# A change to a kernel

A Trainium2 kernel in Tile for eight cores. Each change is traced through the code before it is run; then its result is given, and at the end why.

## The inputs

From the reference program:

~~~python
D_MODEL = 1024
BATCH = 1
SEQ = 256
DEPTH = 1
RET_HEADS = 8
RET_QK_DIM = 64
RET_V_DIM = 128
RET_CHUNK = 128
ROPE_BASE = 10000.0
MOBA_HEADS = 8
MOBA_HEAD_DIM = 64
MOBA_BLOCK = 256
MOBA_TOPK = 3
MOBA_Q_CHUNK = 32
REL_BUCKETS = 32
REL_MAX_DIST = 2048
PEER_HEADS = 8
PEER_N_KEYS = 128
PEER_N_EXPERTS = PEER_N_KEYS * PEER_N_KEYS
PEER_QUERY_DIM = 256
PEER_TOPK = 16
PEER_TOKEN_CHUNK = 128
NORM_EPS = 1e-6
NEG_INF = -1e30
RET_QK_W = RET_HEADS * RET_QK_DIM
RET_V_W = RET_HEADS * RET_V_DIM
MOBA_W = MOBA_HEADS * MOBA_HEAD_DIM
IN_SIZES = (RET_QK_W, RET_QK_W, RET_V_W, RET_V_W, MOBA_W, MOBA_W, MOBA_W, D_MODEL, D_MODEL)
IN_WIDTH = sum(IN_SIZES)
kernel_name = "hybrid_retention_moba_peer_layer"
_drawn_inputs = setup_float32
def setup_float32(seed: int = 0) -> dict:
    key = jax.random.key(0)
    ks = jax.random.split(key, 14)
    f32 = jnp.float32
    nrm = lambda k, shape, scale: jax.random.normal(k, shape, f32) * scale
    return {
        "x": nrm(ks[0], (BATCH, SEQ, D_MODEL), 1.0),
        "mix_norm_g": 1.0 + nrm(ks[1], (DEPTH, D_MODEL), 0.1),
        "w_in": nrm(ks[2], (DEPTH, D_MODEL, IN_WIDTH), D_MODEL ** -0.5),
        "ret_w_branch": nrm(ks[3], (DEPTH, RET_V_W, D_MODEL), RET_V_W ** -0.5),
        "moba_q_gain": 1.0 + nrm(ks[4], (DEPTH, MOBA_HEAD_DIM), 0.1),
        "moba_k_gain": 1.0 + nrm(ks[5], (DEPTH, MOBA_HEAD_DIM), 0.1),
        "moba_w_branch": nrm(ks[6], (DEPTH, MOBA_W, D_MODEL), MOBA_W ** -0.5),
        "rel_bias": nrm(ks[7], (REL_BUCKETS, MOBA_HEADS), 0.5),
        "w_out": nrm(ks[8], (DEPTH, D_MODEL, D_MODEL), D_MODEL ** -0.5),
        "ffn_norm_g": 1.0 + nrm(ks[9], (DEPTH, D_MODEL), 0.1),
        "peer_w_q": nrm(ks[10], (DEPTH, D_MODEL, PEER_HEADS * PEER_QUERY_DIM), D_MODEL ** -0.5),
        "peer_sub_keys": nrm(ks[11], (DEPTH, PEER_HEADS, 2, PEER_N_KEYS, PEER_QUERY_DIM // 2), (PEER_QUERY_DIM // 2) ** -0.5),
        "peer_u": nrm(ks[12], (DEPTH, PEER_N_EXPERTS, D_MODEL), D_MODEL ** -0.5),
        "peer_v": nrm(ks[13], (DEPTH, PEER_N_EXPERTS, D_MODEL), D_MODEL ** -0.5),
    }
def setup_float32(seed=0):
    import zlib
    import numpy as np
    out = dict(_drawn_inputs(seed))
    spreads = {}
    factors = {'moba_q_gain': 6.11,
     'moba_k_gain': 5.314,
     'ffn_norm_g': 8.0,
     'peer_w_q': 3.923,
     'peer_sub_keys': 3.931,
     'peer_u': 4.33,
     'peer_v': 3.913}
    for name, (base, spread) in spreads.items():
        noise = np.random.default_rng([zlib.crc32(name.encode()), seed]).standard_normal(out[name].shape)
        drawn = base * np.exp(spread * noise) if base else spread * noise
        out[name] = __import__('jax').numpy.asarray(drawn.astype(out[name].dtype))
    for name, factor in factors.items():
        out[name] = (out[name] * factor).astype(out[name].dtype)
    return out
def setup_inputs():
    return {k: jnp.asarray(v).astype(jnp.bfloat16) for k, v in setup_float32(0).items()}
~~~

## The kernel

This version passes the check below. Lines that stand in the diff are not repeated here, as marked.

~~~python
import math
import numpy as np
import ml_dtypes
import concourse.bass as bass
import concourse.tile as tile
from concourse import mybir
DT = mybir.dt
BF, F16, F32, U32, I32 = DT.bfloat16, DT.float16, DT.float32, DT.uint32, DT.int32
AF = mybir.ActivationFunctionType
OP = mybir.AluOpType
AX = mybir.AxisListType
ALL = ("core_a", "core_b", "hbm")
GROUPS = [list(range(8))]
EPS = 1e-6
NEG = -1e30
def input_shard_spec():
    return {
        "ret_w_branch": (None, None, ALL),
        "moba_w_branch": (None, None, ALL),
        "rel_bias": (None, ALL),
        "w_out": (None, None, ALL),
        "peer_w_q": (None, None, ALL),
        "peer_sub_keys": (None, ALL, None, None, None),
        "peer_u": (None, ALL, None),
        "peer_v": (None, ALL, None),
    }
def _tables():
    bf = ml_dtypes.bfloat16
    half = 32
    inv = np.float32(10000.0) ** (-np.arange(half, dtype=np.float32) / np.float32(half))
    ang = np.arange(256, dtype=np.float32)[:, None] * inv[None, :].astype(np.float32)
    c, s = np.cos(ang), np.sin(ang)
    rope = np.stack([np.concatenate([c, c], 1), np.concatenate([-s, s], 1)], 1)
    rope = rope.reshape(2, 128, 2, 64).transpose(1, 0, 2, 3)
    lg = np.log1p(-np.exp2(-5.0 - np.arange(8, dtype=np.float64)))
    rel = np.arange(256)[None, :] - np.arange(256)[:, None]
    dec = np.where(rel >= 0, np.exp(np.maximum(rel, 0)[None] * lg[:, None, None]), 0.0)
    dec = np.concatenate([dec[:, :128, :], dec[:, 128:, 128:]], 2) / 8
    n = np.arange(256)
    nf = np.maximum(n, 1).astype(np.float32)
    large = 16 + (np.log(nf / np.float32(16)) / np.float32(math.log(2048 / 16)) * np.float32(16)).astype(np.int32)
    bucket = np.where(n < 16, n, np.minimum(large, 31))
    oh = np.zeros((33, 384), np.float32)
    for m in range(384):
        if m <= 255:
            oh[bucket[255 - m], m] = 1
# ... lines 47 to 53 stand in the diff
        oh=oh.astype(bf),
# ... lines 55 to 61 stand in the diff
    nc = tc.nc
    out = outs[0]
    tab = {k: nc.inline_tensor(v, name="tab_" + k) for k, v in _tables().items()}
    pid = nc.partition_id()
    ET = mybir.EngineType
    with (
        tc.sbuf_pool(name="big", bufs=1) as big,
        tc.sbuf_pool(name="wk", bufs=2) as wk,
        tc.sbuf_pool(name="ub", bufs=4) as ub,
        tc.psum_pool(name="tp", bufs=2) as tp,
        tc.psum_pool(name="mm", bufs=4) as mm,
        tc.psum_pool(name="pa", bufs=2) as pa,
        tc.tile_pool(name="dr", bufs=1, space=bass.MemoryType.DRAM) as dr,
        tc.manual_schedule(engines={ET.PE, ET.DVE, ET.Activation, ET.SP}),
    ):
        v, a, g, pe = nc.vector, nc.scalar, nc.gpsimd, nc.tensor
        def B(name, shape, dtype, tag=None):
            return big.tile(shape, dtype, name=name, tag=tag or name)
        def MM(name, shape=(128, 512), dtype=F32):
# ... lines 81 to 147 stand in the diff
        g.memset(ones32[:], 1.0)
        onesb = B("onesb", [128, 1], BF)
        g.memset(onesb[:], 1.0)
        nhalf = B("nhalf", [128, 2], F32)
        g.memset(nhalf[:], -0.5)
        def prsqrt(ap, add):
            g.tensor_scalar(ap, ap, add, None, OP.add)
            g.tensor_tensor(ap, ap, nhalf[:], OP.pow)
        ss = B("ss", [128, 2], F32)
# ... lines 157 to 211 stand in the diff
            for c in range(2):
# ... lines 213 to 244 stand in the diff
        for t in range(2):
            r3 = rqv[:, t, 0:128].rearrange("p (c d) -> p c d", c=2)
            v.tensor_tensor(m1[:, t], r3, rope[:, t, 0:1, :].to_broadcast([128, 2, 64]), OP.mult)
            for h in range(2):
# ... lines 249 to 257 stand in the diff
            ps = MM("psS")
# ... lines 259 to 266 stand in the diff
            nm = wk.tile([128, 1], F32, name="nm")
            v.tensor_reduce(nm[:], psS[t][:, 0:n], AX.X, OP.max, negate=True)
            z = wk.tile([128, 1], F32, name="z")
# ... lines 270 to 285 stand in the diff
            p16 = wk.tile([128, 256], F16, name="p16")
            v.tensor_scalar(p16[:, 0:n], p32s[t][:, 0:n], zs[t][:], None, OP.mult)
            p16s.append(p16)
        rs16 = B("rs16", [128, 384], F16)
        v.tensor_tensor(rs16[:], psr[:, 0:384], dec[:], OP.mult)
        pT = B("pT", [128, 3, 128], F16)
        ptp = TP("ptp", [128, 3, 128], F16)
# ... lines 293 to 318 stand in the diff
        on = B("on", [128, 2, 128], F32)
        for t in range(2):
            v.tensor_scalar(on[:, t, :], pso[t][:, 0:128], mvar[:, t, 0:1], mvar[:, t, 1:2], OP.subtract, OP.mult)
# ... lines 322 to 327 stand in the diff
            cc.remote_dma_broadcast_einops(gath_a[:], atT[:], remote_sem=cc.sems[0], repeat="R p f -> S p R f")
            cc.remote_dma_broadcast_einops(gath_r[:], grT[:], remote_sem=cc.sems[1], repeat="R p f -> S p R f")
            cc.wait_inc(cc.sems[0], 16, acquire=[gath_a[:]])
# ... lines 331 to 340 stand in the diff
        gho = B("gho", [128, 1], F32)
        pxo = TP("pxo", [128, 256], BF)
# ... lines 343 to 384 stand in the diff
        for r in range(8):
            pe.matmul(psy[:, 0:256], wr[:, r, :], gath_r[:, r, :], start=(r == 0), stop=(r == 7))
        mb_ = B("mb_", [128, 256], F32)
        ma_ = B("ma_", [128, 256], F32)
        m16 = B("m16", [128, 256], F16)
        v.scalar_tensor_tensor(mb_[:], tg[:, 1, :], 1.0, psz[:, 0:256], OP.add, OP.mult)
        v.scalar_tensor_tensor(ma_[:], tg[:, 0, :], 1.0, psy[:, 0:256], OP.add, OP.mult)
        v.tensor_tensor(m16[:], ma_[:], mb_[:], OP.add)
        gath_m = B("gath_m", [128, 8, 256], F16, "t4a")
# ... lines 394 to 400 stand in the diff
        x2 = B("x2", [128, 256], F32)
        x2h = B("x2h", [128, 256], F16)
        sq = B("sq", [128, 256], BF)
        pay = B("pay", [128, 260], DT.uint16)
        payf = pay[:, 0:256].bitcast(F16)
        v.scalar_tensor_tensor(x2[:], px[:, 0:256], 0.5, xoT[:], OP.mult, OP.add)
        a.activation(sq[:], x2[:], AF.Square, scale=1.0 / 32)
        v.scalar_tensor_tensor(payf, px[:, 0:256], gho[:], xog[:], OP.mult, OP.add)
# ... lines 409 to 431 stand in the diff
        prb2 = TP("prb2", [128, 256], F32)
        for t in range(2):
            pe.matmul(prb2[:, t * 128:(t + 1) * 128], ones32[:], diag2[:, t, :], start=True, stop=True)
# ... lines 435 to 440 stand in the diff
        def topk_a(t):
            ps = psc[t]
            top = wk.tile([128, 2, 16], F32, name="top")
            tix = wk.tile([128, 2, 16], U32, name="tix")
            tif = wk.tile([128, 2, 16], F32, name="tif")
            srs = [wk.tile([128, 128], F32, name="sr%d" % c) for c in range(2)]
            sc = [ps[:, c * 128:(c + 1) * 128] for c in range(2)]
            for c in range(2):
                v.max(top[:, c, 0:8], sc[c])
            for c in range(2):
# ... lines 451 to 456 stand in the diff
            for c in range(2):
# ... lines 458 to 463 stand in the diff
            pos = wk.tile([128, 16], U32, name="pos")
            v.max(fin[:, 0:8], cf)
            v.match_replace(cr[:], fin[:, 0:8], cf, -3e38)
            v.max(fin[:, 8:16], cr[:])
            dlt = wk.tile([128, 16], F32, name="dlt")
            th2 = wk.tile([128, 16], F32, name="th2")
# ... lines 470 to 482 stand in the diff
            v.reciprocal(ex[:], ex[:])
            v.scalar_tensor_tensor(ex[:], th2[:], 1.0, ex[:], OP.add, OP.mult, accum_out=z[:])
            v.reciprocal(z[:], z[:])
            v.tensor_scalar(pk[:, 2, :], ex[:], z[:], None, OP.mult)
            ab = wk.tile([128, 2, 16], U32, name="ab")
            abf = wk.tile([128, 2, 16], F32, name="abf")
            v.tensor_scalar(ab[:, 0, :], pos[:], 4, None, OP.logical_shift_right)
            v.tensor_scalar(ab[:, 1, :], pos[:], 15, None, OP.bitwise_and)
            v.tensor_copy(abf[:], ab[:])
            for c in range(2):
                eq = wk.tile([128, 16, 16], F32, name="eq")
                v.tensor_tensor(eq[:], abf[:, c, :, None].to_broadcast([128, 16, 16]),
                                iof[:, None, :].to_broadcast([128, 16, 16]), OP.is_equal)
                v.tensor_tensor(eq[:], eq[:], tif[:, c, None, :].to_broadcast([128, 16, 16]), OP.mult)
# ... lines 497 to 503 stand in the diff
                   pti[0:16, 0:384].rearrange("k (q s t) -> k q s t", q=3, s=8))
            with tc.collective(replica_groups=GROUPS, shared_outs=[idx[t][:].rearrange("p q t -> p (q t)")], sems=1, stream="e3%d" % t) as cc:
                cc.remote_dma_broadcast_einops(idx[t][:].rearrange("p q t -> p (q t)"), idxT[t][:].rearrange("k s q t -> k (s q t)"),
                                               remote_sem=cc.sems[0], rearrange="R k (S f) -> S (R k) f")
                cc.wait_inc(cc.sems[0], 16, acquire=[idx[t][:].rearrange("p q t -> p (q t)")])
        AT = B("AT", [128, 16, 256], F16, "t16")
        def uphase(j0, j1):
            for j in range(j0, j1):
                ps = MM("psu")
                for k in range(8):
                    pe.matmul(ps[:, 0:256], uT[:, k, j * 128:(j + 1) * 128], h2[:, k, :], start=(k == 0), stop=(k == 7))
                a.activation(AT[:, j, :], ps[:, 0:256], AF.Gelu)
        P1 = [B("P1%d" % t, [128, 128, 16], F16, "xg%d" % t) for t in range(2)]
        P2 = [B("P2%d" % t, [128, 128, 16], F16, ("x_sb", "wqT")[t]) for t in range(2)]
# ... lines 518 to 538 stand in the diff
                cc.wait_inc(cc.sems[0], 16, acquire=[o_])
        def hphase(t):
            for j in range(0, 16, 4):
                v.tensor_tensor(HT[t][:, j:j + 4, :].rearrange("p j (r t) -> p j r t", r=8),
                                AT[:, j:j + 4, t * 128:(t + 1) * 128].rearrange("p j (r t) -> p j r t", r=8),
                                grx[t][:, :, j:j + 4, :].rearrange("p r j t -> p j r t"), OP.mult)
        vv = v_sb[:].rearrange("p j (s h c) -> p j h s c", s=8, h=2)
        accs = {}
        def vphase(t, h):
            ac = pa.tile([128, 512], F32, name="ac", tag="pa")
            for j in range(16):
                pe.matmul(ac[:].rearrange("p (s c) -> p s c", s=8), HT[t][:, j, :], vv[:, j, h], start=(j == 0), stop=(j == 15))
            part = wk.tile([128, 512], BF, name="part")
            a.copy(part[:, 0:256], ac[:, 0:256])
            v.tensor_copy(part[:, 256:512], ac[:, 256:512])
            ri = wk.tile([128, 8, 64], BF, name="ri")
            with tc.collective(replica_groups=GROUPS, shared_outs=[ri[:]], sems=1, stream="e5%d%d" % (t, h)) as cc:
                cc.remote_dma_broadcast_einops(ri[:], part[:], remote_sem=cc.sems[0], rearrange="R p (S c) -> S p R c")
                cc.wait_inc(cc.sems[0], 16, acquire=[ri[:]])
            accs[t, h] = ri
        def tail(t, h):
            ri = accs[t, h]
            ps = MM("prd", (128, 64))
            pe.matmul(ps[:], x2h[:, t * 128:(t + 1) * 128], id16[:, h * 64:(h + 1) * 64], start=True, stop=False)
            for r in range(8):
                pe.matmul(ps[:], ident, ri[:, r, :], start=False, stop=(r == 7))
            red = wk.tile([128, 64], BF, name="red")
            v.tensor_copy(red[:], ps[:])
            fo = wk.tile([128, 8, 64], BF, name="fo")
            with tc.collective(replica_groups=GROUPS, shared_outs=[fo[:]], sems=1, stream="e6%d%d" % (t, h)) as cc:
# ... lines 569 to 592 stand in the diff
        vphase(1, 0)
        tail(0, 1)
        vphase(1, 1)
        tail(1, 0)
        tail(1, 1)
~~~

## The check

Each version is built for the chip and then run in the instruction-level simulator with its race detector on. The run must end, and the outputs must be finite and agree with the reference within bounds. A version can fail by a data race, a semaphore race, a deadlock, NaN or inf, wrong values, a read of memory that it has not written, or a refusal by the build. The simulator fills memory that was never written with NaN and refuses most reads of bytes that still belong to an earlier tile. Tile gives a tile its slot at its first write; tiles of one tag take their slots in the order in which the code first writes them, while other ready work may be reordered; a deadlock over slots is found when the kernel is built.

## Change 1, to the kernel above

~~~diff
--- before.py
+++ after.py
@@ -47,7 +47,6 @@
         else:
             oh[32, m] = 1
     eye = np.eye(128, dtype=np.float32)
-    io = np.tile(np.arange(128, dtype=np.float32)[None, :, None], (128, 1, 16))
     return dict(
         rope=np.ascontiguousarray(rope.astype(np.float16)),
         dec=dec.astype(np.float16),
@@ -55,7 +54,7 @@
         eye32=eye,
         eyes=np.stack([eye, eye[::-1]], 1).astype(bf),
         eye16=np.stack([eye, eye / 8], 1).astype(np.float16),
-        iot=io.astype(np.float16),
+        io16=np.tile(np.arange(128, dtype=np.float32), (128, 1)).astype(np.float16),
         iof=np.tile(np.arange(16, dtype=np.float32), (128, 1)),
     )
 def kernel(tc, ins, outs):
@@ -81,67 +80,64 @@
             return mm.tile(list(shape), dtype, name=name, tag="mm")
         def TP(name, shape, dtype):
             return tp.tile(list(shape), dtype, name=name, tag="tp")
-        eyes = B("eyes", [128, 2, 128], BF)
-        a.dma_start(eyes[:], tab["eyes"][:])
+        wrm = B("wrm", [128, 2], F32)
+        v.memset(wrm[:], 0.0)
+        a.activation(wrm[:, 1:2], wrm[:, 0:1], AF.Exp)
         x_sb = B("x_sb", [128, 2, 1024], BF)
         xv = ins["x"][0].rearrange("(a p) d -> p a d", p=128)
-        for t in range(2):
-            nc.sync.dma_start(x_sb[:, t, :], xv[:, t, :])
+        eyes = B("eyes", [128, 2, 128], BF)
+        oh = B("oh", [33, 384], BF)
         grow = B("grow", [11, 128], BF)
         v.memset(grow[:], 0.0)
-        a.dma_start(grow[0:8, :], ins["mix_norm_g"][0].rearrange("(k p) -> k p", p=128))
-        a.dma_start(grow[8:9, :], ins["ffn_norm_g"][:, bass.ds(pid * 128, 128)])
-        a.dma_start(grow[9:10, 0:64], ins["moba_q_gain"][:])
-        a.dma_start(grow[10:11, 0:64], ins["moba_k_gain"][:])
         rb = B("rb", [33, 1], BF)
         v.memset(rb[32:33, :], NEG)
-        a.dma_start(rb[0:32, :], ins["rel_bias"][:])
-        oh = B("oh", [33, 384], BF)
+        nc.sync.dma_start(x_sb[:, 0, :], xv[:, 0, :])
+        a.dma_start(eyes[:], tab["eyes"][:])
+        nc.sync.dma_start(x_sb[:, 1, :], xv[:, 1, :])
+        g.dma_start(grow[0:8, :], ins["mix_norm_g"][0].rearrange("(k p) -> k p", p=128))
+        g.dma_start(rb[0:32, :], ins["rel_bias"][:])
         a.dma_start(oh[:], tab["oh"][:])
+        g.dma_start(grow[8:9, :], ins["ffn_norm_g"][:, bass.ds(pid * 128, 128)])
+        g.dma_start(grow[9:10, 0:64], ins["moba_q_gain"][:])
+        g.dma_start(grow[10:11, 0:64], ins["moba_k_gain"][:])
         w_in = ins["w_in"][0].rearrange("(k p) n -> p k n", p=128)
         w_sb = B("w_sb", [128, 8, 832], BF, "t16")
         segs = [(3072, 64, 0), (3584, 64, 64), (4096, 64, 128), (0, 64, 192), (512, 64, 256),
                 (1024, 128, 320), (2048, 128, 448), (4608, 128, 576), (5632, 128, 704)]
-        for src, wd, dst in segs[:5]:
-            nc.sync.dma_start(w_sb[:, :, dst:dst + wd], w_in[:, :, bass.ds(pid * wd + src, wd)])
+        def load_w(lo, hi):
+            for src, wd, dst in segs[lo:hi]:
+                nc.sync.dma_start(w_sb[:, :, dst:dst + wd], w_in[:, :, bass.ds(pid * wd + src, wd)])
+        load_w(0, 5)
+        w16 = B("w16", [1, 384], BF)
+        wdram = dr.tile([1, 384], BF, name="wdram")
+        hank = B("hank", [128, 256], BF)
         eye32 = B("eye32", [128, 128], F32)
-        nc.sync.dma_start(eye32[:], tab["eye32"][:])
         rope = B("rope", [128, 2, 2, 64], F16)
-        nc.sync.dma_start(rope[:], tab["rope"][:])
         eye16 = B("eye16", [128, 2, 128], F16)
-        nc.sync.dma_start(eye16[:], tab["eye16"][:])
-        for src, wd, dst in segs[5:7]:
-            nc.sync.dma_start(w_sb[:, :, dst:dst + wd], w_in[:, :, bass.ds(pid * wd + src, wd)])
         dec = B("dec", [128, 384], F16)
-        nc.sync.dma_start(dec[:], tab["dec"][bass.ds(pid, 1)].rearrange("a p n -> p (a n)"))
-        for src, wd, dst in segs[7:]:
-            nc.sync.dma_start(w_sb[:, :, dst:dst + wd], w_in[:, :, bass.ds(pid * wd + src, wd)])
         xo = B("xo", [128, 2, 128], BF)
-        nc.sync.dma_start(xo[:], xv[:, :, bass.ds(pid * 128, 128)])
         wr = B("wr", [128, 8, 128], BF)
-        nc.sync.dma_start(wr[:], ins["ret_w_branch"][0].rearrange("(k p) n -> p k n", p=128))
         wm = B("wm", [64, 8, 128], BF)
-        nc.sync.dma_start(wm[:], ins["moba_w_branch"][0].rearrange("(k p) n -> p k n", p=64))
         keys = B("keys", [128, 2, 128], BF)
-        nc.sync.dma_start(keys[:], ins["peer_sub_keys"][0, 0].rearrange("c n d -> n c d"))
         wq = B("wq", [128, 8, 256], BF)
-        nc.sync.dma_start(wq[:], ins["peer_w_q"][0].rearrange("(k p) n -> p k n", p=128))
         wo = B("wo", [128, 8, 128], BF)
-        nc.sync.dma_start(wo[:], ins["w_out"][0].rearrange("(k p) n -> p k n", p=128))
         iof = B("iof", [128, 16], F32)
-        nc.sync.dma_start(iof[:], tab["iof"][:])
+        io16 = B("io16", [128, 128], F16)
+        iot = B("iot", [128, 128, 16], F16)
         u_in = ins["peer_u"][0].rearrange("(j p) d -> p j d", p=128)
-        u_sb = []
-        for j in range(0, 16, 2):
-            ut = ub.tile([128, 2, 1024], BF, name="u_sb")
-            nc.sync.dma_start(ut[:], u_in[:, j:j + 2, :])
-            u_sb.append(ut)
-        iot = B("iot", [128, 128, 16], F16)
-        nc.sync.dma_start(iot[:], tab["iot"][:])
+        u_sb = {}
         v_sb = B("v_sb", [128, 16, 1024], BF)
         v_in = ins["peer_v"][0].rearrange("(j p) d -> p j d", p=128)
-        for j in range(0, 16, 4):
-            nc.sync.dma_start(v_sb[:, j:j + 4, :], v_in[:, j:j + 4, :])
+        gscr = dr.tile([1, 64], F16, name="gscr")
+        ngate = [0]
+        def gate(ap):
+            n = ngate[0]
+            ngate[0] += 1
+            nc.sync.dma_start(gscr[0:1, 2 * n:2 * n + 2], ap)
+        def load_u(c):
+            ut = ub.tile([128, 2, 1024], BF, name="u_sb")
+            nc.sync.dma_start(ut[:], u_in[:, 2 * c:2 * c + 2, :])
+            u_sb[c] = ut
         ident, anti = eyes[:, 0, :], eyes[:, 1, :]
         id16, id16_8 = eye16[:, 0, :], eye16[:, 1, :]
         ones32 = B("ones32", [128, 128], F32)
@@ -157,55 +153,65 @@
         rstd = B("rstd", [128, 2], F32)
         rsh = B("rsh", [128, 2], F32)
         e2 = B("e2", [128, 2], F32)
-        for t in range(2):
+        def xsq(t):
             junk = wk.tile([128, 1024], BF, name="junk", bufs=1)
             a.activation(junk[:], x_sb[:, t, :], AF.Square, scale=1.0 / 32, accum_out=ss[:, t:t + 1])
+        xsq(0)
         xgs = [B("xg%d" % t, [128, 8, 128], F32, "xg%d" % t) for t in range(2)]
         xh = B("xh", [128, 8, 256], F16, "t4a")
         xl = B("xl", [128, 8, 256], F16, "t4b")
         pts = []
+        pg = MM("pg", (128, 16), BF)
+        gT = B("gT", [128, 16], F32)
+        gT2 = B("gT2", [128, 16], F32)
+        pe.transpose(pg[:, 0:8], grow[0:8, :], ident[0:8, 0:8])
+        v.tensor_copy(gT[:, 0:8], pg[:, 0:8])
         for t in range(2):
             pt = TP("pt", [128, 8, 128], BF)
             for k in range(8):
                 pe.transpose(pt[:, k, :], x_sb[:, t, k * 128:(k + 1) * 128], ident)
             pts.append(pt)
-            if t == 0:
-                pg = MM("pg", (128, 16), BF)
-                pe.transpose(pg[:, 0:11], grow[:], ident[0:11, 0:11])
-                gT = B("gT", [128, 16], F32)
-                v.tensor_copy(gT[:, 0:11], pg[:, 0:11])
         pw = MM("pw")
         pe.matmul(pw[0:1, 0:384], rb[:], oh[:], start=True, stop=True)
-        w16 = B("w16", [1, 384], BF)
-        wdram = dr.tile([1, 384], BF, name="wdram")
-        hank = B("hank", [128, 256], BF)
         for t in range(2):
             v.tensor_tensor(xgs[t][:], pts[t][:], gT[:, 0:8, None].to_broadcast([128, 8, 128]), OP.mult)
             a.copy(xh[:, :, t * 128:(t + 1) * 128], xgs[t][:])
-        v.tensor_copy(w16[:], pw[0:1, 0:384])
-        a.dma_start(wdram[:], w16[:])
+            if t == 0:
+                v.tensor_copy(w16[:], pw[0:1, 0:384])
+        nc.sync.dma_start(wdram[:], w16[:])
+        load_w(5, 7)
         hs_ = wdram[:]
-        a.dma_start(hank[:], bass.AP(tensor=hs_.tensor, offset=hs_.offset, ap=[[1, 128], [1, 256]]))
+        nc.sync.dma_start(hank[:], bass.AP(tensor=hs_.tensor, offset=hs_.offset, ap=[[1, 128], [1, 256]]))
+        nc.sync.dma_start(eye32[:], tab["eye32"][:])
+        nc.sync.dma_start(rope[:], tab["rope"][:])
+        nc.sync.dma_start(eye16[:], tab["eye16"][:])
+        nc.sync.dma_start(dec[:], tab["dec"][bass.ds(pid, 1)].rearrange("a p n -> p (a n)"))
+        load_w(7, 9)
+        nc.sync.dma_start(xo[:], xv[:, :, bass.ds(pid * 128, 128)])
+        nc.sync.dma_start(wr[:], ins["ret_w_branch"][0].rearrange("(k p) n -> p k n", p=128))
+        nc.sync.dma_start(wm[:], ins["moba_w_branch"][0].rearrange("(k p) n -> p k n", p=64))
+        xsq(1)
+        v.tensor_tensor(xl[:, :, 0:128], xgs[0][:], xh[:, :, 0:128], OP.subtract)
+        v.tensor_tensor(xl[:, :, 128:256], xgs[1][:], xh[:, :, 128:256], OP.subtract)
         g.tensor_scalar(rstd[:], ss[:], EPS, None, OP.add)
         g.tensor_tensor(rstd[:], rstd[:], nhalf[:], OP.pow)
-        v.tensor_tensor(xl[:, :, 0:128], xgs[0][:], xh[:, :, 0:128], OP.subtract)
-        v.tensor_tensor(xl[:, :, 128:256], xgs[1][:], xh[:, :, 128:256], OP.subtract)
-        v.tensor_scalar(rsh[:], rstd[:], 0.5, None, OP.mult)
         v.tensor_scalar(e2[:], ss[:], EPS, EPS, OP.add, OP.mult)
-        gk = B("gk", [64, 1], F32)
-        v.scalar_tensor_tensor(gk[:], gT[0:64, 9:10], 0.125, gT[0:64, 10:11], OP.mult, OP.mult)
         mv16 = B("mv16", [128, 2, 64], F16)
         qkn = B("qkn", [128, 2, 128], F32)
         hq = B("hq", [128, 2, 2], F32)
-        psA = []
-        for t in range(2):
-            ps = MM("psA")
-            psA.append(ps)
-            sl = slice(t * 128, (t + 1) * 128)
-            for k in range(8):
-                pe.matmul(ps[:, 0:192], xh[:, k, sl], w_sb[:, k, 0:192], start=(k == 0), stop=False)
-            for k in range(8):
-                pe.matmul(ps[:, 0:128], xl[:, k, sl], w_sb[:, k, 0:128], start=False, stop=(k == 7))
+        psA = [MM("psA%d" % t) for t in range(2)]
+        ts_ = [slice(t * 128, (t + 1) * 128) for t in range(2)]
+        for t in range(2):
+            for k in range(8):
+                pe.matmul(psA[t][:, 0:192], xh[:, k, ts_[t]], w_sb[:, k, 0:192], start=(k == 0), stop=False)
+        for t in range(2):
+            for k in range(8):
+                pe.matmul(psA[t][:, 0:128], xl[:, k, ts_[t]], w_sb[:, k, 0:128], start=False, stop=(k == 7))
+        pg2 = TP("pg2", (128, 16), BF)
+        pe.transpose(pg2[:, 0:11], grow[:], ident[0:11, 0:11])
+        v.tensor_copy(gT2[:, 0:11], pg2[:, 0:11])
+        gk = B("gk", [64, 1], F32)
+        v.scalar_tensor_tensor(gk[:], gT2[0:64, 9:10], 0.125, gT2[0:64, 10:11], OP.mult, OP.mult)
         for t in range(2):
             ps = psA[t]
             junk2 = wk.tile([128, 2, 64], F32, name="junk2")
@@ -213,32 +219,29 @@
                 s_ = ps[:, c * 64:(c + 1) * 64]
                 a.activation(junk2[:, c, :], s_, AF.Square, scale=0.125, accum_out=hq[:, t, c:c + 1])
             prsqrt(hq[:, t, :], e2[:, t:t + 1])
-            a.activation(mv16[:, t, :], ps[:, 128:192], AF.Copy, scale=rstd[:, t:t + 1])
             v.tensor_tensor(qkn[:, t, :].rearrange("p (c d) -> p c d", c=2),
                             ps[:, 0:128].rearrange("p (c d) -> p c d", c=2),
                             hq[:, t, :, None].to_broadcast([128, 2, 64]), OP.mult)
+        v.tensor_scalar(rsh[:], rstd[:], 0.5, None, OP.mult)
         diag = B("diag", [128, 2, 128], F32)
-        for t in range(2):
-            a.activation(diag[:, t, :], eye32[:], AF.Copy, scale=rstd[:, t:t + 1])
         rqv = B("rqv", [128, 2, 256], F16)
         th = B("th", [128, 2, 128], F32)
         s1 = B("s1", [128, 2, 128], F32)
         pq = TP("pqk", [128, 2, 256], F32)
         qT = B("qT", [64, 256], F32)
         kT = B("kT", [64, 256], F32)
-        for t in range(2):
-            ps = MM("psB")
-            sl = slice(t * 128, (t + 1) * 128)
-            for k in range(8):
-                pe.matmul(ps[:, 0:384], xh[:, k, sl], w_sb[:, k, 192:576], start=(k == 0), stop=(k == 7))
-            for c in range(2):
-                pe.transpose(pq[0:64, c, sl], qkn[:, t, c * 64:(c + 1) * 64], eye32[:])
-            if t == 1:
-                a.copy(qT[:], pq[0:64, 0, :])
-                v.tensor_scalar(kT[:], pq[0:64, 1, :], gk[:], None, OP.mult)
-            a.activation(rqv[:, t, :], ps[:, 0:256], AF.Copy, scale=rstd[:, t:t + 1])
-            a.activation(th[:, t, :], ps[:, 256:384], AF.Tanh, scale=rsh[:, t:t + 1])
-            v.scalar_tensor_tensor(s1[:, t, :], th[:, t, :], 1.0, ps[:, 256:384], OP.add, OP.mult)
+        psB = [MM("psB%d" % t) for t in range(2)]
+        for t in range(2):
+            for k in range(8):
+                pe.matmul(psB[t][:, 0:128], xh[:, k, ts_[t]], w_sb[:, k, 192:320], start=(k == 0), stop=(k == 7))
+            a.activation(rqv[:, t, 0:128], psB[t][:, 0:128], AF.Copy, scale=rstd[:, t:t + 1])
+        for t in range(2):
+            a.activation(mv16[:, t, :], psA[t][:, 128:192], AF.Copy, scale=rstd[:, t:t + 1])
+        for t in range(2):
+            for c in range(2):
+                pe.transpose(pq[0:64, c, ts_[t]], qkn[:, t, c * 64:(c + 1) * 64], eye32[:])
+        a.copy(qT[:], pq[0:64, 0, :])
+        v.tensor_scalar(kT[:], pq[0:64, 1, :], gk[:], None, OP.mult)
         m1 = B("m1", [128, 2, 2, 64], F32)
         m2 = B("m2", [128, 2, 2, 64], F32)
         rqk16 = B("rqk16", [128, 2, 2, 64], F16)
@@ -249,9 +252,8 @@
                 o_, i_ = slice(h * 32, h * 32 + 32), slice(32 - h * 32, 64 - h * 32)
                 v.tensor_tensor(m2[:, t, :, o_], r3[:, :, i_], rope[:, t, 1:2, o_].to_broadcast([128, 2, 32]), OP.mult)
         v.tensor_tensor(rqk16[:], m1[:], m2[:], OP.add)
-        prb = TP("prb", [128, 256], F32)
-        for t in range(2):
-            pe.matmul(prb[:, t * 128:(t + 1) * 128], ones32[:], diag[:, t, :], start=True, stop=True)
+        for t in range(2):
+            a.activation(diag[:, t, :], eye32[:], AF.Copy, scale=rstd[:, t:t + 1])
         psS = []
         for t in range(2):
             n = 128 * (t + 1)
@@ -259,8 +261,6 @@
             psS.append(ps)
             pe.matmul(ps[:, 0:n], qT[:, t * 128:(t + 1) * 128], kT[:, 0:n], start=True, stop=False)
             pe.matmul(ps[:, 0:n], anti, hank[:, 256 - n:256], start=False, stop=True)
-        rbc = B("rbc", [128, 256], F32)
-        p16s = []
         nms, zs, p32s = [], [], []
         for t in range(2):
             n = 128 * (t + 1)
@@ -270,16 +270,19 @@
             p32 = wk.tile([128, 256], F32, name="p32")
             a.activation(p32[:, 0:n], psS[t][:, 0:n], AF.Exp, bias=nm[:], accum_out=z[:])
             zs.append(z); p32s.append(p32)
-        a.copy(rbc[:], prb[:])
         prt = TP("prt", [128, 2, 256], F16)
         for t in range(2):
             for c in range(2):
                 pe.transpose(prt[0:64, c, t * 128:(t + 1) * 128], rqk16[:, t, c, :], id16)
         rT = B("rT", [64, 2, 256], F16)
         a.copy(rT[:], prt[0:64])
+        for t in range(2):
+            for k in range(8):
+                pe.matmul(psB[t][:, 128:384], xh[:, k, ts_[t]], w_sb[:, k, 320:576], start=(k == 0), stop=(k == 7))
         psr = MM("psr")
         pe.matmul(psr[:, 0:256], rT[:, 1, 0:128], rT[:, 0, :], start=True, stop=True)
         pe.matmul(psr[:, 256:384], rT[:, 1, 128:256], rT[:, 0, 128:256], start=True, stop=True)
+        p16s = []
         for t in range(2):
             n = 128 * (t + 1)
             v.reciprocal(zs[t][:], zs[t][:])
@@ -293,26 +296,42 @@
         for t in range(2):
             for j in range(t + 1):
                 pe.transpose(ptp[:, t + j, :], p16s[t][:, j * 128:(j + 1) * 128], id16)
-        a.copy(pT[:], ptp[:])
-        pso = []
-        for t in range(2):
-            ps = MM("pso")
-            pso.append(ps)
-            pe.matmul(ps[:, 0:128], rs16[:, t * 128:(t + 1) * 128], rqv[:, 0, 128:256], start=True, stop=(t == 0))
-            if t == 1:
-                pe.matmul(ps[:, 0:128], rs16[:, 256:384], rqv[:, 1, 128:256], start=False, stop=True)
+        v.tensor_copy(pT[:], ptp[:])
+        for t in range(2):
+            a.activation(rqv[:, t, 128:256], psB[t][:, 128:256], AF.Copy, scale=rstd[:, t:t + 1])
+        for t in range(2):
+            a.activation(th[:, t, :], psB[t][:, 256:384], AF.Tanh, scale=rsh[:, t:t + 1])
+            v.scalar_tensor_tensor(s1[:, t, :], th[:, t, :], 1.0, psB[t][:, 256:384], OP.add, OP.mult)
         po = MM("po")
         pe.matmul(po[0:64, 0:128], mv16[:, 0, :], pT[:, 0, :], start=True, stop=True)
         pe.matmul(po[0:64, 128:256], mv16[:, 0, :], pT[:, 1, :], start=True, stop=False)
         pe.matmul(po[0:64, 128:256], mv16[:, 1, :], pT[:, 2, :], start=False, stop=True)
         atT = B("atT", [64, 256], F16)
         a.copy(atT[:], po[0:64, 0:256])
+        pso = []
+        for t in range(2):
+            ps = MM("pso")
+            pso.append(ps)
+            pe.matmul(ps[:, 0:128], rs16[:, t * 128:(t + 1) * 128], rqv[:, 0, 128:256], start=True, stop=(t == 0))
+            if t == 1:
+                pe.matmul(ps[:, 0:128], rs16[:, 256:384], rqv[:, 1, 128:256], start=False, stop=True)
         mvar = B("mvar", [128, 2, 2], F32)
         for t in range(2):
             st = wk.tile([128, 6], F32, name="st")
             v.bn_stats(st[:], pso[t][:, 0:128])
             v.bn_aggr(mvar[:, t, :], st[:])
         prsqrt(mvar[:, :, 1], EPS)
+        prb = TP("prb", [128, 256], F32)
+        for t in range(2):
+            pe.matmul(prb[:, t * 128:(t + 1) * 128], ones32[:], diag[:, t, :], start=True, stop=True)
+        rbc = B("rbc", [128, 256], F32)
+        a.copy(rbc[:], prb[:])
+        psG = []
+        for c in range(2):
+            ps = MM("psG")
+            psG.append(ps)
+            for k in range(8):
+                pe.matmul(ps[:, 0:256], w_sb[:, k, 576 + c * 128:704 + c * 128], xh[:, k, :], start=(k == 0), stop=(k == 7))
         grT = B("grT", [128, 256], F16)
         pgr = TP("pgr", [128, 2, 128], F16)
         gr = B("gr", [128, 2, 128], F16)
@@ -322,6 +341,11 @@
             v.scalar_tensor_tensor(gr[:, t, :], on[:, t, :], rsh[:, t:t + 1], s1[:, t, :], OP.mult, OP.mult)
             pe.transpose(pgr[:, t, :], gr[:, t, :], id16)
         v.tensor_copy(grT[:], pgr[:].rearrange("p a b -> p (a b)"))
+        gate(grT[0:1, 0:2])
+        nc.sync.dma_start(wo[:], ins["w_out"][0].rearrange("(k p) n -> p k n", p=128))
+        nc.sync.dma_start(wq[:], ins["peer_w_q"][0].rearrange("(k p) n -> p k n", p=128))
+        nc.sync.dma_start(keys[:], ins["peer_sub_keys"][0, 0].rearrange("c n d -> n c d"))
+        load_u(0)
         gath_r = B("gath_r", [128, 8, 256], F16, "t4c")
         gath_a = B("gath_a", [64, 8, 256], F16, "t4d")
         with tc.collective(replica_groups=GROUPS, shared_outs=[gath_a[:], gath_r[:]], sems=2, stream="e1") as cc:
@@ -331,10 +355,7 @@
             cc.wait_inc(cc.sems[1], 16, acquire=[gath_r[:]])
         tg = B("tg", [128, 2, 256], F32)
         for c in range(2):
-            ps = MM("psG")
-            for k in range(8):
-                pe.matmul(ps[:, 0:256], w_sb[:, k, 576 + c * 128:704 + c * 128], xh[:, k, :], start=(k == 0), stop=(k == 7))
-            v.tensor_tensor(tg[:, c, :], ps[:, 0:256], rbc[:], OP.mult)
+            v.tensor_tensor(tg[:, c, :], psG[c][:, 0:256], rbc[:], OP.mult)
             a.activation(tg[:, c, :], tg[:, c, :], AF.Tanh, scale=0.5)
         xoT = B("xoT", [128, 256], F32)
         xog = B("xog", [128, 256], F32)
@@ -343,42 +364,14 @@
         for t in range(2):
             pe.transpose(pxo[:, t * 128:(t + 1) * 128], xo[:, t, :], ident)
         a.copy(xoT[:], pxo[:])
-        a.activation(xog[:], pxo[:], AF.Copy, scale=gT[:, 8:9])
-        v.tensor_scalar(gho[:], gT[:, 8:9], 0.5, None, OP.mult)
-        keysT = B("keysT", [128, 2, 128], BF)
-        wqT = B("wqT", [128, 2, 1024], BF)
-        wqk = B("wqk", [128, 8, 256], F16)
-        ptk = TP("ptk", [128, 2, 128], BF)
-        for c in range(2):
-            pe.transpose(ptk[:, c, :], keys[:, c, :], ident)
-        v.tensor_copy(keysT[:], ptk[:])
-        for c in range(2):
-            ptq = TP("ptq", [128, 8, 128], BF)
-            for k in range(8):
-                pe.transpose(ptq[:, k, :], wq[:, k, c * 128:(c + 1) * 128], ident)
-            (v.tensor_copy if c else a.copy)(wqT[:, c, :], ptq[:].rearrange("p k d -> p (k d)"))
-        for k2 in range(4):
-            ps = MM("pwk", (128, 2, 256))
-            for kk in range(2):
-                for c in range(2):
-                    k = k2 * 2 + kk
-                    pe.matmul(ps[:, kk, c * 128:(c + 1) * 128], wqT[:, c, k * 128:(k + 1) * 128], keysT[:, c, :],
-                              start=True, stop=True)
-            if k2 % 2:
-                v.tensor_copy(wqk[:, k2 * 2:k2 * 2 + 2, :], ps[:])
-            else:
-                a.copy(wqk[:, k2 * 2:k2 * 2 + 2, :], ps[:])
+        a.activation(xog[:], pxo[:], AF.Copy, scale=gT2[:, 8:9])
+        v.tensor_scalar(gho[:], gT2[:, 8:9], 0.5, None, OP.mult)
         uT = B("uT", [128, 8, 2048], BF)
-        def utrans(j0, j1):
-            for j in range(j0, j1):
-                ptu = TP("ptu", [128, 8, 128], BF)
-                for k in range(8):
-                    pe.transpose(ptu[:, k, :], u_sb[j // 2][:, j % 2, k * 128:(k + 1) * 128], ident)
-                if j % 2:
-                    v.tensor_copy(uT[:, :, j * 128:(j + 1) * 128], ptu[:])
-                else:
-                    a.copy(uT[:, :, j * 128:(j + 1) * 128], ptu[:])
-        utrans(0, 2)
+        def utrans(j, eng):
+            ptu = TP("ptu", [128, 8, 128], BF)
+            for k in range(8):
+                pe.transpose(ptu[:, k, :], u_sb[j // 2][:, j % 2, k * 128:(k + 1) * 128], ident)
+            (v.tensor_copy if eng is v else a.copy)(uT[:, :, j * 128:(j + 1) * 128], ptu[:])
         psy, psz = MM("psy"), MM("psz")
         for r in range(8):
             pe.matmul(psz[:, 0:256], wm[:, r, :], gath_a[:, r, :], start=(r == 0), stop=(r == 7))
@@ -394,7 +387,33 @@
         with tc.collective(replica_groups=GROUPS, shared_outs=[gath_m[:]], sems=1, stream="e2") as cc:
             cc.remote_dma_broadcast_einops(gath_m[:], m16[:], remote_sem=cc.sems[0], repeat="R p f -> S p R f")
             cc.wait_inc(cc.sems[0], 16, acquire=[gath_m[:]])
-        utrans(2, 8)
+        gate(m16[0:1, 0:2])
+        nc.sync.dma_start(iof[:], tab["iof"][:])
+        nc.sync.dma_start(io16[:], tab["io16"][:])
+        load_u(1)
+        keysT = B("keysT", [128, 2, 128], BF)
+        wqT = B("wqT", [128, 2, 1024], BF)
+        wqk = B("wqk", [128, 8, 256], F16)
+        ptk = TP("ptk", [128, 2, 128], BF)
+        for c in range(2):
+            pe.transpose(ptk[:, c, :], keys[:, c, :], ident)
+        v.tensor_copy(keysT[:], ptk[:])
+        for c in range(2):
+            ptq = TP("ptq", [128, 8, 128], BF)
+            for k in range(8):
+                pe.transpose(ptq[:, k, :], wq[:, k, c * 128:(c + 1) * 128], ident)
+            (v.tensor_copy if c else a.copy)(wqT[:, c, :], ptq[:].rearrange("p k d -> p (k d)"))
+        for k2 in range(4):
+            ps = MM("pwk", (128, 2, 256))
+            for kk in range(2):
+                for c in range(2):
+                    k = k2 * 2 + kk
+                    pe.matmul(ps[:, kk, c * 128:(c + 1) * 128], wqT[:, c, k * 128:(k + 1) * 128], keysT[:, c, :],
+                              start=True, stop=True)
+            if k2 % 2:
+                v.tensor_copy(wqk[:, k2 * 2:k2 * 2 + 2, :], ps[:])
+            else:
+                a.copy(wqk[:, k2 * 2:k2 * 2 + 2, :], ps[:])
         px = MM("px")
         for r in range(8):
             pe.matmul(px[:, 0:256], wo[:, r, :], gath_m[:, r, :], start=(r == 0), stop=(r == 7))
@@ -409,23 +428,28 @@
         pss2 = MM("pss2", (128, 2))
         for t in range(2):
             pe.matmul(pss2[:, t:t + 1], sq[:, t * 128:(t + 1) * 128], onesb[:], start=True, stop=True)
-        v.tensor_copy(pay[:, 256:260].bitcast(F32), pss2[:])
+        v.tensor_scalar(pay[:, 256:260].bitcast(F32), pss2[:], EPS / 8, None, OP.add)
         a.copy(x2h[:], x2[:])
         gx = B("gx", [128, 8, 260], DT.uint16, "t4b")
         gxf = gx[:, :, 0:256].bitcast(F16)
         with tc.collective(replica_groups=GROUPS, shared_outs=[gx[:]], sems=1, stream="e2b") as cc:
             cc.remote_dma_broadcast_einops(gx[:], pay[:], remote_sem=cc.sems[0], repeat="R p f -> S p R f")
             cc.wait_inc(cc.sems[0], 16, acquire=[gx[:]])
-        utrans(8, 16)
+        gate(x2h[0:1, 0:2])
+        for c in range(2, 5):
+            load_u(c)
+        a.activation(wrm[:, 1:2], wrm[:, 0:1], AF.Gelu)
+        for j in range(4):
+            utrans(j, v if j % 2 else a)
+        a.copy(iot[:], io16[:, :, None].to_broadcast([128, 128, 16]))
         r2 = B("r2", [128, 2], F32)
         v.tensor_reduce(r2[:], gx[:, :, 256:260].bitcast(F32).rearrange("p r t -> p t r"), AX.X, OP.add)
-        prsqrt(r2[:], EPS)
-        psc = []
-        for t in range(2):
-            ps = MM("psc")
-            psc.append(ps)
-            for k in range(8):
-                pe.matmul(ps[:, 0:256], gxf[:, k, t * 128:(t + 1) * 128], wqk[:, k, :], start=(k == 0), stop=(k == 7))
+        g.tensor_tensor(r2[:], r2[:], nhalf[:], OP.pow)
+        psc = [pa.tile([128, 512], F32, name="psc%d" % t, tag="pa") for t in range(2)]
+        def scores(t):
+            for k in range(8):
+                pe.matmul(psc[t][:, 0:256], gxf[:, k, t * 128:(t + 1) * 128], wqk[:, k, :], start=(k == 0), stop=(k == 7))
+        scores(0)
         diag2 = B("diag2", [128, 2, 128], F32, "diag")
         for t in range(2):
             a.activation(diag2[:, t, :], eye32[:], AF.Copy, scale=r2[:, t:t + 1])
@@ -435,6 +459,7 @@
         r2bc = B("r2bc", [128, 256], F16)
         a.copy(r2bc[:], prb2[:])
         h2 = B("h2", [128, 8, 256], F16, "t4c")
+        scores(1)
         idxT = [B("idxT%d" % t, [16, 8, 3, 16], F16) for t in range(2)]
         idx = [B("idx%d" % t, [128, 3, 16], F16) for t in range(2)]
         tk = [dict() for _ in range(2)]
@@ -451,6 +476,9 @@
                 v.match_replace(srs[c][:], top[:, c, 0:8], sc[c], -3e38)
             for c in range(2):
                 v.max(top[:, c, 8:16], srs[c][:])
+            if t == 0:
+                for k in range(0, 8, 2):
+                    v.tensor_tensor(h2[:, k:k + 2, :], gxf[:, k:k + 2, :], r2bc[:, None, :].to_broadcast([128, 2, 256]), OP.mult)
             cand = wk.tile([128, 16, 16], F32, name="cand")
             v.tensor_tensor(cand[:], top[:, 0, :, None].to_broadcast([128, 16, 16]),
                             top[:, 1, None, :].to_broadcast([128, 16, 16]), OP.add)
@@ -458,6 +486,9 @@
                 v.max_index(tix[:, c, 0:8], top[:, c, 0:8], sc[c])
                 v.max_index(tix[:, c, 8:16], top[:, c, 8:16], srs[c][:])
             v.tensor_copy(tif[:], tix[:])
+            tk[t].update(tif=tif, cand=cand)
+        def topk_m(t):
+            cand = tk[t]["cand"]
             cf = cand[:].rearrange("p a b -> p (a b)")
             cr = wk.tile([128, 256], F32, name="cr")
             fin = wk.tile([128, 16], F32, name="fin")
@@ -470,13 +501,13 @@
             rsc = wk.tile([128, 1], F32, name="rsc")
             v.tensor_scalar(rsc[:], r2[:, t:t + 1], 0.5, None, OP.mult)
             v.tensor_scalar(dlt[:], fin[:], fin[:, 0:1], None, OP.subtract)
-            a.activation(th2[:], dlt[:], AF.Tanh, scale=rsc[:])
             v.max_index(pos[:, 0:8], fin[:, 0:8], cf)
             v.max_index(pos[:, 8:16], fin[:, 8:16], cr[:])
-            tk[t].update(tif=tif, pos=pos, th2=th2)
+            tk[t].update(pos=pos, th2=th2, dlt=dlt, rsc=rsc)
         def topk_b(t):
             tif, pos, th2 = (tk[t][n] for n in ("tif", "pos", "th2"))
             pk = wk.tile([128, 3, 16], F32, name="pk")
+            a.activation(th2[:], tk[t]["dlt"][:], AF.Tanh, scale=tk[t]["rsc"][:])
             z = wk.tile([128, 1], F32, name="z2")
             ex = wk.tile([128, 16], F32, name="ex")
             v.tensor_scalar(ex[:], th2[:], -1.0, 1.0, OP.mult, OP.add)
@@ -497,7 +528,7 @@
                 v.tensor_reduce(pk[:, c, :], eq[:], AX.X, OP.add)
             tk[t]["pk"] = pk
         def topk_c(t):
-            pti = MM("pti")
+            pti = TP("pti", (128, 512), F32)
             for q in range(3):
                 pe.transpose(pti[0:16, q * 128:(q + 1) * 128], tk[t]["pk"][:, q, :], eye32[:])
             a.copy(idxT[t][:].rearrange("k s q t -> k q s t"),
@@ -518,21 +549,19 @@
         gs = [B("gs%d" % t, [128, 8, 16, 16], F16, ("t4d", "t4a")[t]) for t in range(2)]
         grx = [B("grx%d" % t, [128, 8, 16, 16], F16, ("wq", "grx1")[t]) for t in range(2)]
         HT = [B("HT%d" % t, [128, 16, 128], F16, ("t4c", "t4d")[t]) for t in range(2)]
-        def onehot(t, eng):
-            ib = [idx[t][:, q, None, :].to_broadcast([128, 128, 16]) for q in range(3)]
-            eng.tensor_tensor(P2[t][:], iot[:], ib[1], OP.is_equal)
-            eng.tensor_tensor(P1[t][:], iot[:], ib[0], OP.is_equal)
-            eng.tensor_tensor(P1[t][:], P1[t][:], ib[2], OP.mult)
-        def gphase(t):
+        def onehot(t, q):
+            sl = slice(q * 4, q * 4 + 4)
+            ib = [idx[t][:, n, None, sl].to_broadcast([128, 128, 4]) for n in range(3)]
+            v.tensor_tensor(P2[t][:, :, sl], iot[:, :, sl], ib[1], OP.is_equal)
+            v.tensor_tensor(P1[t][:, :, sl], iot[:, :, sl], ib[0], OP.is_equal)
+            v.tensor_tensor(P1[t][:, :, sl], P1[t][:, :, sl], ib[2], OP.mult)
+        def gphase(t, q):
             gv = gs[t][:].rearrange("p c j t -> p t (c j)")
-            for t0 in range(0, 16, 4):
-                ps = MM("psg", (128, 4, 128))
-                for q in range(4):
-                    pe.matmul(ps[:, q, :], P2[t][:, :, t0 + q], P1[t][:, :, t0 + q], start=True, stop=True)
-                if t0 % 8:
-                    v.tensor_copy(gv[:, t0:t0 + 4, :], ps[:])
-                else:
-                    a.copy(gv[:, t0:t0 + 4, :], ps[:])
+            ps = MM("psg", (128, 4, 128))
+            for i in range(4):
+                pe.matmul(ps[:, i, :], P2[t][:, :, q * 4 + i], P1[t][:, :, q * 4 + i], start=True, stop=True)
+            a.copy(gv[:, q * 4:q * 4 + 4, :], ps[:])
+        def exch4(t):
             o_, i_ = [q[t][:].rearrange("p c j t -> p c (j t)") for q in (grx, gs)]
             with tc.collective(replica_groups=GROUPS, shared_outs=[o_], sems=1, stream="e4%d" % t) as cc:
                 cc.remote_dma_broadcast_einops(o_, i_, remote_sem=cc.sems[0], rearrange="R p S f -> S p R f")
@@ -569,24 +598,50 @@
                 cc.remote_dma_broadcast_einops(fo[:], red[:], remote_sem=cc.sems[0], repeat="R p c -> S p R c")
                 cc.wait_inc(cc.sems[0], 16, acquire=[fo[:]])
             nc.sync.dma_start(out[0, t * 128:(t + 1) * 128, :].rearrange("p (r h c) -> p h r c", r=8, h=2)[:, h], fo[:])
-        for k in range(0, 8, 2):
-            v.tensor_tensor(h2[:, k:k + 2, :], gxf[:, k:k + 2, :], r2bc[:, None, :].to_broadcast([128, 2, 256]), OP.mult)
         topk_a(0)
-        uphase(0, 5)
+        topk_m(0)
+        def uu(j):
+            if j + 4 < 16:
+                utrans(j + 4, a)
+            uphase(j, j + 1)
+            if j % 2 and 5 + j // 2 < 8:
+                load_u(5 + j // 2)
+            if j >= 5 and j % 1 == 0 and j - 5 < 8:
+                gate(AT[0:1, j, 0:2])
+                c = j - 5
+                nc.sync.dma_start(v_sb[:, 2 * c:2 * c + 2, :], v_in[:, 2 * c:2 * c + 2, :])
+        for j in range(4):
+            uu(j)
         topk_b(0)
-        uphase(5, 8)
+        for j in range(4, 6):
+            uu(j)
         topk_c(0)
-        uphase(8, 11)
         topk_a(1)
-        onehot(0, v)
-        uphase(11, 16)
+        for j in range(6, 8):
+            uu(j)
+        for q in range(4):
+            onehot(0, q)
+        gphase(0, 0)
+        uu(8)
+        gphase(0, 1)
+        uu(9)
+        gphase(0, 2)
+        gphase(0, 3)
+        exch4(0)
+        topk_m(1)
+        for j in range(10, 13):
+            uu(j)
+        hphase(0)
         topk_b(1)
+        for j in range(13, 16):
+            uu(j)
         topk_c(1)
-        gphase(0)
-        onehot(1, v)
-        hphase(0)
-        gphase(1)
+        for q in range(4):
+            onehot(1, q)
         vphase(0, 0)
+        for q in range(4):
+            gphase(1, q)
+        exch4(1)
         vphase(0, 1)
         tail(0, 0)
         hphase(1)
~~~

### Trace

1. The hunks, in order.
 - Tables: `iot` leaves, `io16` [128,128] F16 arrives.
 - Prologue: `wrm` warm-up tile; small loads move to `g.dma_start`; weight loads are postponed behind `gate(ap)` (2-element DMA into `gscr`); `u_sb` becomes a dict over `ub` (4 slots).
 - Norm/QKV: `xsq(t)` split; `pg` carries 8 columns, new `pg2` (tag tp) and `gT2` carry 11; `psA0/1`, `psB0/1` (tag mm) filled in two passes.
 - Attention: `prb`, `psG`, `pso`, `po`, `pT` copies reordered.
 - Key folding moves behind exchange e2; `utrans(j, eng)`.
 - `pay` gets `EPS / 8`; `r2` pow on GPSIMD; `psc` moves to tag pa; `iot` built by ACT from `io16`.
 - `topk_a` split into `topk_a`/`topk_m`, h2 written inside `topk_a(0)`; `pti` moves to tag tp.
 - `onehot(t, q)`, `gphase(t, q)`, `exch4(t)` split by quarters.
 - Main sequence: `uu(j)`, and new places for `hphase(0)`, `topk_b`, `topk_c`.

2. Prologue. `v.memset(wrm[:], 0.0)` covers both columns before the activation reads column 0. `grow` and `rb[32:33]` are memset before the DMAs that overwrite parts of them, and Tile orders those. `pe.transpose(pg[:, 0:8], grow[0:8, :], ident[0:8, 0:8])` reads rows written by the memset and the first DMA. `gT[:, 0:8]` is the only part of `gT` still read; reads of columns 8, 9, 10 go to `gT2`, written by `v.tensor_copy(gT2[:, 0:11], pg2[:, 0:11])`. An 11-element bf16 transpose spills a zero into element 11, which the Trainium skill's PSUM page describes; the tile has 16 columns and element 11 is not read. Closed.

3. Gates. Calls: grT, m16, x2h, then AT for j = 5..12, so 11 in all; the last writes `gscr[0:1, 20:22]`, inside 64. All sources are F16, as is `gscr`, so no cast is asked of the SP queue. Closed by `2 * n:2 * n + 2`.

4. `ub` slots. c = 0..3 take the four slots. c = 4 needs c = 0 released, by `utrans(0)` and `utrans(1)`, which wait on nothing later on SP. In `uu`, j = 1 loads c = 5 (c = 1 freed by utrans 2, 3); j = 3 loads c = 6 (c = 2 freed by utrans 4, 5 in uu(0), uu(1)); j = 5 loads c = 7 (c = 3 freed by utrans 6, 7). uu(6) transposes 10, from c = 5; uu(10) transposes 14, from c = 7. Every entry exists before use. v_sb chunks c = 0..7 cover 16 rows. Closed.

5. Tag mm, four slots. pg, pw, psA0, psA1 fill them; psB0 and psB1 follow the `gT` and `w16` copies. psS0 and psS1 follow psA0 and psA1, released by the squares, the qkn multiply and the mv16 copy, all ahead of anything needing psS. Then psr: psB0 and psB1 remain live until `s1`, which sits behind `rs16` (a reader of psr) on DVE. Does psr have to wait for psB0? Slots come from a free pool, and psS0 is released after its max and Exp, so psr can use that one. po takes psS1's slot, pso0 takes psr's after `rs16`, pso1 takes the next freed by s1 or atT, and psG0/1 follow. No cycle with a free pool.

6. psB's second group: `pe.matmul(psB[t][:, 128:384], ..., start=(k == 0))` clears the written-bits of the bank while columns 0:128 already hold a finished group. Only bits are cleared, as the Trainium skill's PSUM page states, and that group receives no further matmul. psA0 and psA1 are separate tiles, so their interleaved groups do not clear each other. Closed.

7. Tags tp and pa. tp order pt, pt, pg2, pqk, prt, ptp, prb, pgr, pxo: each third tile waits on a reader written earlier (xgs, gT2 copy, qT/kT, rT, pT, rbc). psc0/psc1 fill pa; `ac` of vphase(0,0) needs psc0, released after topk_a(0). Closed.

8. r2: eight payloads each carrying `EPS / 8` sum to EPS, so `g.tensor_tensor(r2[:], r2[:], nhalf[:], OP.pow)` sees the same value as before. r2 is in SBUF, legal for GPSIMD. `iot` is written by `a.copy` from `io16`, loaded after the m16 gate, before onehot. Closed.

9. One-hot quarters: q = 0 covers columns 0:4, q = 3 covers 12:16; `gphase(0, q)` reads columns q*4 .. q*4+3, written by the four `onehot(0, q)` calls ahead of it. `exch4(0)` follows all four. Closed.

10. Main sequence around `hphase(0)`. Order: uu(0..3), topk_b(0), uu(4..5), uu(6..7), uu(8), uu(9), exch4(0), topk_m(1), uu(10..12), `hphase(0)`, topk_b(1), uu(13..15). Which AT rows exist when hphase(0) is reached? `uphase(j, j + 1)` writes `AT[:, j, :]`, so rows 0..12. The body of hphase is unchanged: `for j in range(0, 16, 4)` with input `AT[:, j:j + 4, t * 128:(t + 1) * 128]`. First trip reads 0..3, the middle trip j = 8 reads 8..11, the last j = 12 reads 12..15. Rows 13, 14 and 15 have no earlier write. The old order ran `uphase(11, 16)` before hphase(0), so those rows were complete.

11. Could something delay that read until the rows are written? Tile derives dependencies from code order, so the later Gelu writes of rows 13..15 become writes after a read, and wait for hphase(0). They cannot supply the values.

12. Does that make a cycle? HT0 has tag "t4c", held by h2, which PE reads through uu(15). DVE therefore waits at the first HT0 write for the matmuls of j = 13, 14, 15. Those need three mm slots; psu12 is drained by a Gelu coded earlier, and psg tiles by ACT copies coded earlier, so the three fit in four slots without any Gelu of 13..15. The th2 activation of topk_b(1) needs only topk_m(1), ahead of hphase(0) on DVE. PE finishes uu(15), h2 is released, DVE proceeds. ACT's Gelu for row 13 waits on DVE, not the reverse. No cycle follows when each engine keeps only its own order.

13. What do rows 13..15 hold? AT has tag "t16", before it w_sb of 8 * 832 * 2 = 13312 bytes per partition. Rows 13..15 are bytes 6656 to 8191, inside the w_sb area. They still belong to the earlier tile, so the simulator refuses the read.

14. Remaining places. hphase(1) comes after all uu calls. HT1 (t4d) follows gs0, whose last reader is exch4(0). gs1 (t4a) follows gath_m. P2[1] (wqT) follows the pwk matmuls. None adds a fault.

15. Weighing. The read of AT rows 13..15 in the last trip of hphase(0) is certain on every schedule, because code order fixes it. A build-time deadlock around h2 and HT0, or around psr, would need a stricter slot rule than a free pool, and is only possible. The forecast is that the version fails at hphase(0), j = 12, reading bytes that still belong to w_sb.

Verdict before the run: it reads memory that it has not written, or goes out of bounds (chance of passing: 4 in 100).

### Result

The version read memory that it had not written, or went out of bounds.

~~~text
concourse.bass_interp.WorkerFailure: Worker process crashed during simulation: 1 (exit code 1), 2 (exit code 1), 4 (exit code 1), 5 (exit code 1), 6 (exit code 1), 7 (exit code 1)
Worker 1 raised RuntimeError: Attempt to read data for sbuf tensor AT_676 (id: 110) accessed memory that's potentially conflicting with
- w_sb_142 (line 78, id: 12)
(The other workers' errors are in this exception's `raised`, and on stderr.)
~~~

## Trying a fix

Steps 10 and 13 found it. The message's AT_676 read is hphase(0) at j = 12 reaching rows 13 to 15, which still belong to w_sb_142 of tag "t16". The call must follow uu(15), the last writer of AT, and still precede vphase(0, 0), the first reader of HT0.

~~~diff
--- before.py
+++ after.py
@@ -632,8 +632,8 @@
         for j in range(10, 13):
             uu(j)
-        hphase(0)
         topk_b(1)
         for j in range(13, 16):
             uu(j)
+        hphase(0)
         topk_c(1)
         for q in range(4):
~~~

All sixteen AT rows are now written before hphase(0) reads them, and uu(15), the last reader of h2, comes before HT0 takes tag "t4c". The Gelus of rows 13 to 15 no longer wait for a DVE read, so the move adds no cycle. vphase(0, 0) still comes later. The remaining risk is a second fault that the crash hid, in the second half's exchanges or the final values; the slot orders found in the trace make that less likely. Chance of passing: 88 in 100.

The patched version passed the check.

The run confirms that the build, race checks and values hold in the simulator; the patched version was not run on a chip. The patch cures the fault. The unsplit call has to follow uu(15) because of one of its four trips: j = 12 alone reads rows 13 to 15. The first three give up their place ahead of `topk_b(1)`, though their writes to `HT[0]` already waited for h2's last matmul.

## Why change 1 failed

Dependencies follow code order, so a read takes what was written before it in the code, and a write placed later waits for that read instead of feeding it. In the first kernel `uphase(11, 16)` ahead of `hphase(0)` protected the same loop. A chip would be harmed too (not run): by the code, stale weight bytes would be multiplied into `HT[0]`, and the values would be wrong.

The trace in hindsight. Steps 10, 11 and 13 decided it and hold. One detail of step 2 is false: the DMA into `rb[0:32, :]` does not overwrite any part of `rb[32:33, :]`, since the two are disjoint; its conclusion stands. The failing version was built and reached simulation, so neither build-time deadlock that step 15 left possible, around `psr` or around h2 and `HT0`, occurred. The patched version's pass agrees with the closings of steps 2 to 9 and 14 in the simulator, though no run tested those hunks one by one.

To carry over. When a phase that consumes a tile is moved between the calls that fill it row by row, check that every row its loop reads, the last trip's rows included, is written before it in code order.
